# A change to a kernel

A Trainium2 kernel in raw Bass. Each change is traced through the code before it is run; then its result is given, and at the end why.

## The inputs

From the reference program:

~~~python
D_MODEL = 1024
BATCH = 1
SEQ = 128
DEPTH = 1
DEC_BATCH = 1
DEC_SEQ = 1024
PAST_LEN = 128
GRID_W = 64
D_MIX = D_MODEL
D_POOL = D_MIX // 2
POOL_WINDOWS = (2, 4, 8, 16)
POOL_GROUP = D_POOL // len(POOL_WINDOWS)
D_SSM = D_MIX - D_POOL
SSM_P = 16
SSM_G = D_SSM // SSM_P
SSM_N = 64
D_FF = 4 * D_MODEL
EPS = 1e-6
kernel_name = "hybrid_pool_s5_dit_prefix_step"
F32 = jnp.float32
_drawn_inputs = setup_inputs
def setup_inputs(seed: int = 0) -> dict:
    key = jax.random.key(seed)
    ks = iter(jax.random.split(key, 40))
    def nrm(shape, scale):
        return jax.random.normal(next(ks), shape, F32) * scale
    n_idx = jnp.arange(SSM_N, dtype=F32)
    return {
        "x_prompt": nrm((BATCH, SEQ, D_MODEL), 1.0),
        "x_sample": nrm((DEC_BATCH, DEC_SEQ, D_MODEL), 1.0),
        "state_ssm": nrm((DEC_BATCH, DEPTH, 2, SSM_G, SSM_N, 2), 0.3),
        "c": nrm((DEC_BATCH, D_MODEL), 1.0),
        "c_ctx": nrm((D_MODEL,), 1.0),
        "norm_mix": 1.0 + nrm((DEPTH, D_MODEL), 0.02),
        "norm_mlp": 1.0 + nrm((DEPTH, D_MODEL), 0.02),
        "w_ada": nrm((DEPTH, D_MODEL, 6 * D_MODEL), 0.5 * D_MODEL ** -0.5),
        "b_ada": nrm((DEPTH, 6 * D_MODEL), 0.02),
        "w_in": nrm((DEPTH, D_MODEL, D_MIX), D_MODEL ** -0.5),
        "w_out": nrm((DEPTH, D_MIX, D_MODEL), D_MIX ** -0.5),
        "pool_w": nrm((DEPTH, len(POOL_WINDOWS), POOL_GROUP, POOL_GROUP), POOL_GROUP ** -0.5),
        "pool_scale": 1.0 + nrm((DEPTH, D_POOL), 0.1),
        "ssm_a_re": -0.5 + nrm((DEPTH, 2, SSM_G, SSM_N), 0.01),
        "ssm_a_im": math.pi * n_idx + nrm((DEPTH, 2, SSM_G, SSM_N), 0.01),
        "ssm_log_dt": jax.random.uniform(next(ks), (DEPTH, 2, SSM_G), F32,
                                         math.log(1e-3), math.log(1e-1)),
        "ssm_b_re": nrm((DEPTH, 2, SSM_G, SSM_N, SSM_P), (0.5 / SSM_P) ** 0.5),
        "ssm_b_im": nrm((DEPTH, 2, SSM_G, SSM_N, SSM_P), (0.5 / SSM_P) ** 0.5),
        "ssm_c_re": nrm((DEPTH, 2, SSM_G, SSM_P, SSM_N), (0.5 / SSM_N) ** 0.5),
        "ssm_c_im": nrm((DEPTH, 2, SSM_G, SSM_P, SSM_N), (0.5 / SSM_N) ** 0.5),
        "ssm_d": nrm((DEPTH, SSM_G, SSM_P), 1.0),
        "ssm_w_glu": nrm((DEPTH, D_SSM, D_SSM), D_SSM ** -0.5),
        "w_mlp1": nrm((DEPTH, D_MODEL, D_FF), D_MODEL ** -0.5),
        "w_mlp2": nrm((DEPTH, D_FF, D_MODEL), D_FF ** -0.5),
        "norm_out": 1.0 + nrm((D_MODEL,), 0.02),
    }
def setup_inputs(seed=0):
    import zlib
    import numpy as np
    out = dict(_drawn_inputs(seed))
    spreads = {}
    factors = {'state_ssm': 4.738,
     'norm_mix': 3.119,
     'norm_mlp': 6.582,
     'pool_scale': 2.874,
     'ssm_a_re': 4.353,
     'ssm_c_re': 5.579,
     'ssm_c_im': 5.411,
     'norm_out': 2.856}
    for name, (base, spread) in spreads.items():
        noise = np.random.default_rng([zlib.crc32(name.encode()), seed]).standard_normal(out[name].shape)
        drawn = base * np.exp(spread * noise) if base else spread * noise
        out[name] = __import__('jax').numpy.asarray(drawn.astype(out[name].dtype))
    for name, factor in factors.items():
        out[name] = (out[name] * factor).astype(out[name].dtype)
    return out
~~~

## The kernel

This version passes the check below. Parts that the changes do not touch are left out, as marked.

~~~python
import concourse.bass as bass
from concourse import mybir
F32 = mybir.dt.float32
F32R = mybir.dt.float32r
ALU = mybir.AluOpType
ACT = mybir.ActivationFunctionType
P = 128
D = 1024
KB = D // P
LAT, CTX = 1024, 128
T = LAT + CTX
TT = T // P
TG = 384
NG = T // TG
L = 8
CL, CC = LAT // L, CTX // L
CH = CL + CC
G, N, SP = 32, 64, 16
Q = 2 * G
DFF = 4 * D
FC = 256
# ... lines 22 to 26 left out
PITCH = GW + 8
PADDED = 31 * PITCH + 8
CPAD = CTX + 16
KBYTE = 1024
RESERVED = 16 * KBYTE + 128
def build(nc, x_prompt, x_sample, state_ssm, c, c_ctx, norm_mix, norm_mlp, w_ada, b_ada, w_in, w_out, pool_w,
          pool_scale, ssm_a_re, ssm_a_im, ssm_log_dt, ssm_b_re, ssm_b_im, ssm_c_re, ssm_c_im, ssm_d,
          ssm_w_glu, w_mlp1, w_mlp2, norm_out, inv_count, y_prompt, y_sample, new_state):
    V, S, PE, GP = nc.vector, nc.scalar, nc.tensor, nc.gpsimd
    def at(name, shape, offset, dt=F32):
        return nc.alloc_sbuf_tensor_at(name, list(shape), dt, offset=offset)
    R_X, R_W, R_RAW, R_A, R_U, R_P, R_S, R_C = (RESERVED + k * 512 for k in (0, 144, 208, 240, 304, 340, 376, 395))
    XH = at("x_hi", [P, KB, T], R_X, F32R)
    XL = at("x_lo", [P, KB, T], R_X + 36 * KBYTE, F32R)
# ... lines 41 to 52 stand in the diff
    BY = at("b_im_re", [P, Q, SP], R_P + 4 * KBYTE)
    ROW0 = at("ada_row0", [2, 512], R_P + 8 * KBYTE)
    BIAS0 = at("ada_bias0", [1, 2048], R_P + 10 * KBYTE)
    small = [R_U]
# ... lines 57 to 63 left out
    LDT = tiny("log_dt", [Q, 1])
    DT = tiny("dt", [Q, 1])
# ... lines 66 to 77 left out
    PR = at("pow_re", [P, L + 1, Q], R_C + 4096)
    PI = at("pow_im", [P, L + 1, Q], R_C + 6400)
    ID = at("identity", [P, P], R_C + 8704)
    AQ = at("a8_im_signed", [P, Q], R_C + 9216)
    FIN = at("ctx_final", [P, Q], R_C + 9472)
    ADA = [at(f"ada_cols{i}", [P, 2, KB], R_C + 9728 + 64 * i) for i in range(4)]
# ... lines 84 to 87 left out
    STAT = [at(f"stat{i}", [P, TT], R_S + 8192 + 64 * i) for i in range(3)]
    H = at("states", [P, 2, G, CH], R_X)
    CA = at("from_state", [P, Q, P], R_X + 36 * KBYTE)
    ROW2 = at("ada_row2", [2, 512], R_X + 68 * KBYTE)
# ... lines 92 to 101 stand in the diff
    KK = at("kernels", [SP, G, 15, SP], R_A)
    CT = at("ca_tmp", [P, G, SP], R_A + 30 * KBYTE)
# ... lines 104 to 110 stand in the diff
    YR = at("y_rows", [P, 4, T], o3)
    YH = at("y_hi", [P, 4, TG], o3 + 18 * KBYTE, F32R)
    YL = at("y_lo", [P, 4, TG], o3 + 24 * KBYTE, F32R)
    MP = at("pooled_rows", [P, 4, TG], o3 + 30 * KBYTE)
    SZ = [at(f"sigmoid{i}", [P, TG], o3 + 36 * KBYTE + 1536 * i) for i in range(2)]
    SO = at("ssm_out", [P, TG], o3 + 39 * KBYTE)
    GB = at("gate_b", [P, 2, D], R_C)
    FH = at("f_hi", [P, 2, T], o3, F32R)
    FL = at("f_lo", [P, 2, T], o3 + 9 * KBYTE, F32R)
    RL = [at(f"relu{i}", [P, TG], o3 + 18 * KBYTE + 1536 * i) for i in range(2)]
    FT = [at(f"f_tmp{i}", [P, TG], o3 + 21 * KBYTE + 1536 * i) for i in range(2)]
    BT = [at(f"gated{i}", [P, 512], o3 + 24 * KBYTE + 2048 * i) for i in range(4)]
    HT1 = [at(f"h1_tile{i}", [P, KB, P], o3 + 24 * KBYTE + i * 4 * KBYTE) for i in range(2)]
    XN = [at(f"xn_tile{i}", [P, D], o3 + 32 * KBYTE + i * 4 * KBYTE) for i in range(2)]
    NO = at("norm_out_b", [P, D], o3 + 32 * KBYTE)
    SQ = at("square_dump", [P, D], o3 + 36 * KBYTE)
    SQ1 = at("square_dump1", [P, D], o3 + 8 * KBYTE)
    BT3 = [at(f"gated3_{i}", [P, 512], o3 + 2048 * i) for i in range(4)]
    BANK = [nc.alloc_psum_tensor(f"bank{i}", [P, 512], F32) for i in range(8)]
    def scratch(name, shape):
        return nc.dram_tensor(name, shape, F32, kind="Internal").ap()
# ... lines 132 to 149 stand in the diff
    FIRST_GLU = FIRST_ADA2 + N_ADA2
    FIRST_OUT = FIRST_GLU + N_GLU
    FIRST_MLP = FIRST_OUT + N_OUT
    raw_in = [s.raw0, s.raw1, s.raw2, s.raw3]
    PARTS = [1, 0, 2, 3, 4, 5]
    def raw_landed(eng, n):
        eng.wait_ge(raw_in[n % 4], 16 * (n // 4 + 1))
# ... lines 157 to 162 left out
    xs_v = x_sample[0].rearrange("(c j) d -> c j d", j=L)
    xp_v = x_prompt[0].rearrange("(c j) d -> j c d", j=L)
    ys_v = y_sample[0].rearrange("(c j) d -> c j d", j=L)
    yp_v = y_prompt[0].rearrange("(c j) d -> j c d", j=L)
    A_STRAIGHT = 96
    B_STRAIGHT = 72
# ... lines 169 to 183 stand in the diff
        then(copy(ctx(a_, 0, CTX), POOL[:, gi, LAT:T]))
        first, last = 8 * PITCH + 8, (8 + ROWS - 1) * PITCH + 8 + GW
        for st in range(gi + 1):
            back, ahead = (1, 0) if st == 0 else (1 << (st - 1), 1 << (st - 1))
            ext = w // 2 - (1 << st)
            lo, hi = first - ext, last + ext
            then(tt(b_[:, lo:hi], a_[:, lo - back:hi - back], a_[:, lo + ahead:hi + ahead], ALU.add))
            then(tt(ctx(b_, -ext, CTX + ext), ctx(a_, -ext - back, CTX + ext - back),
                    ctx(a_, -ext + ahead, CTX + ext + ahead), ALU.add))
            a_, b_ = b_, a_
        sums = a_
        for st in range(gi + 1):
            back, ahead = (1, 0) if st == 0 else (1 << (st - 1), 1 << (st - 1))
            ext = w // 2 - (1 << st)
# ... lines 198 to 209 stand in the diff
        return ap.rearrange("p (j c) -> p j c", c=CL)
    uds = [s.ud_w0, s.ud_w1, s.ud_w2, s.ud_w3]
    @block.sync
    def _(sp):
        def free(n):
# ... lines 215 to 217 left out
            if m < FIRST_IN:
                sp.wait_ge(s.ada_used, m + 1)
            elif m < FIRST_ADA2:
                sp.wait_ge(s.w_split, m - FIRST_IN + 1)
            elif m < FIRST_GLU:
                sp.wait_ge(s.ada_used, N_ADA0 + m - FIRST_ADA2 + 1)
            else:
                sp.wait_ge(s.w_split, N_IN + m - FIRST_GLU + 1)
        def load(n, dst, src):
            free(n)
            sp.dma_start(dst, src).then_inc(raw_in[n % 4], 16)
# ... lines 229 to 238 left out
        sp.wait_ge(s.wbt, 2 * L)
        for half in range(2):
            sp.wait_ge(uds[2 * half], 16)
            sp.wait_ge(uds[2 * half + 1], 16)
            g0 = 16 * half
            ud = UD[g0 * SP:(g0 + 16) * SP, :].rearrange("(g p) t -> p g t", p=SP)
            for j in range(L):
                dst = U[j * SP:(j + 1) * SP, g0:g0 + 16, :]
                sp.dma_start(dst[:, :, 0:CL], ud[:, :, j * CL:(j + 1) * CL]).then_inc(s.u_in0 if half == 0 else s.u_in1, 16)
                sp.dma_start(dst[:, :, CL:CH], ud[:, :, LAT + j * CC:LAT + (j + 1) * CC])\
                  .then_inc(s.u_in0 if half == 0 else s.u_in1, 16)
        sp.wait_ge(s.mm_act, 24)
# ... lines 251 to 256 stand in the diff
        for i in range(N_GLU):
            n = FIRST_GLU + i
            load(n, RAW[n % 4][:].rearrange("p (k f) -> p k f", k=2), glu_v[:, 2 * i:2 * i + 2, :])
# ... lines 260 to 262 left out
        sp.wait_ge(s.ev_act, 84)
        yd = YD.rearrange("(g p) t -> p g t", p=SP)
        for j in range(L):
            src = Y[j * SP:(j + 1) * SP, :, :]
            sp.dma_start(yd[:, :, j * CL:(j + 1) * CL], src[:, :, 0:CL]).then_inc(s.yd_w, 16)
            sp.dma_start(yd[:, :, LAT + j * CC:LAT + (j + 1) * CC], src[:, :, CL:CH]).then_inc(s.yd_w, 16)
        sp.wait_ge(s.yd_w, 16 * 16)
        yds = YD.rearrange("(k p) t -> p k t", p=P)
        for g, q in enumerate((s.yr0, s.yr1, s.yr2)):
            sp.dma_start(YR[:, :, g * TG:(g + 1) * TG], yds[:, :, g * TG:(g + 1) * TG]).then_inc(q, 16)
        sp.wait_ge(s.fin_ready, 1)
        sp.dma_start(new_state[0, 0].rearrange("d g n r -> (d g) (n r)"), ST[:].rearrange("q n r -> q (n r)")).then_inc(s.fin_out, 16)
        sp.wait_ge(s.md_w0, 16 * 6)
        sp.wait_ge(s.md_w1, 16 * 6)
        mds = MD.rearrange("(k p) t -> p k t", p=P)
        for g in range(NG):
            if g:
                sp.wait_ge(s.mix_pool, g)
            sp.dma_start(MP[:], mds[:, :, g * TG:(g + 1) * TG]).then_inc(s.mp_in, 16)
            if g == 0:
                sp.dma_start(ACC[:, 0:L, :], xs_v).then_inc(s.acc_in, 16)
                for j in range(L):
                    sp.dma_start(ACC[j * CC:(j + 1) * CC, L, :], xp_v[j]).then_inc(s.acc_in, 16)
# ... lines 286 to 288 left out
        with sp.Fori(0, NFC) as ch:
            for i in range(4):
                n = FIRST_MLP + i
                sp.wait_ge(s.w_split, ch * 4 + (N_IN + n - 4 - FIRST_GLU + 1))
                if i < 2:
                    dst, src = RAW[n % 4][:].rearrange("p (k f) -> p k f", k=4), w1_v[:, 4 * i:4 * i + 4, bass.ds(ch * FC, FC)]
                else:
                    dst, src = RAW[n % 4][:], w_mlp2[0, bass.ds(ch * FC + (i - 2) * P, P), :]
                sp.dma_start(dst, src).then_inc(raw_in[n % 4], 16)
        for t in range(TT):
            sp.wait_ge(s.y_final, t + 1)
            if t < L:
                sp.dma_start(ys_v[:, t, :], ACC[:, t, :]).then_inc(s.out_w, 16)
            else:
                for j in range(L):
                    sp.dma_start(yp_v[j], ACC[j * CC:(j + 1) * CC, t, :]).then_inc(s.out_w, 16)
        sp.wait_ge(s.out_w, 16 * (2 * L))
# ... lines 306 to 316 stand in the diff
                         channel_multiplier=1).then_inc(s.id_ready, 1)
        gp.wait_ge(s.id_ready, 1)
        GP.memset(SGN[0:N, :], -1.0).then_inc(s.sgn_ready, 1)
        gp.wait_ge(s.sgn_ready, 1)
        GP.memset(SGN[N:P, :], 1.0).then_inc(s.sgn_ready, 1)
# ... lines 322 to 349 stand in the diff
        for d in range(2):
            for j in range(L):
                e = j + 1 if d == 0 else L - j
                q0 = d * G
                out = CA[:, q0:q0 + G, j * SP:(j + 1) * SP]
                pr = PR[:, e, q0:q0 + G].unsqueeze(2).to_broadcast([P, G, SP])
                pi = PI[:, e, q0:q0 + G].unsqueeze(2).to_broadcast([P, G, SP])
                if n:
                    gp.wait_ge(s.ca_ready, n)
                GP.tensor_tensor(out, C1[:, q0:q0 + G, :], pr, ALU.mult).then_inc(s.ca, 1)
                gp.wait_ge(s.ca, 2 * n + 1)
                GP.tensor_tensor(CT[:], C2[:, q0:q0 + G, :], pi, ALU.mult).then_inc(s.ca, 1)
                n += 1
                gp.wait_ge(s.ca, 2 * n)
                GP.tensor_tensor(out, out, CT[:], ALU.add).then_inc(s.ca_ready, 1)
# ... lines 365 to 380 stand in the diff
            o_ = i % 18
            gp.wait_ge(s.ev_dve, i + 1)
            a = ACC[:, o_ // 2, (o_ % 2) * 512:(o_ % 2) * 512 + 512]
            if i:
                gp.wait_ge(s.acc, i)
            GP.tensor_tensor(a, a, BT3[i % 4][:], ALU.add).then_inc(s.acc, 1)
        gp.wait_ge(s.ev_dve, B_STRAIGHT)
        gp.dma_start(GB[:].rearrange("p a d -> p (a d)"), GD[1].rearrange("a d -> (a d)").partition_broadcast(P)).then_inc(s.gb_in, 16)
        gp.wait_ge(s.tr, 2 * TT)
        gp.dma_start(NO[:], norm_out.partition_broadcast(P)).then_inc(s.no_in, 16)
        with gp.Fori(0, NFC) as ch:
            for i in range(18):
                gp.wait_ge(s.ev_dve, ch * 18 + (B_STRAIGHT + i + 1))
                gp.wait_ge(s.acc, ch * 18 + (B_STRAIGHT + i))
                a = ACC[:, i // 2, (i % 2) * 512:(i % 2) * 512 + 512]
                GP.tensor_tensor(a, a, BT[i % 4][:], ALU.add).then_inc(s.acc, 1)
    @block.scalar
    def _(act):
        for i, (v, n) in enumerate(((c[0], 8), (c_ctx, 8), (norm_mix[0], 8), (norm_mlp[0], 8), (pool_scale[0], 4))):
            act.dma_start(VEC[8 * i:8 * i + n, :], v.rearrange("(k p) -> k p", p=P)).then_inc(s.vec_in, 16)
        act.dma_start(LDT[:], ssm_log_dt[0].rearrange("d g -> (d g)").unsqueeze(1)).then_inc(s.dtab_in, 16)
        act.dma_start(AR[:], ssm_a_re[0].rearrange("d g n -> (d g) n")).then_inc(s.dtab_in, 16)
        act.dma_start(AI[:], ssm_a_im[0].rearrange("d g n -> (d g) n")).then_inc(s.dtab_in, 16)
# ... lines 404 to 406 left out
        for dst, top, bot in ((BX, ssm_b_re, ssm_b_im), (BY, ssm_b_im, ssm_b_re)):
# ... lines 408 to 418 left out
        def stats(t, src, dump, base):
            S.activation(dump, src, ACT.Square, accum_out=STAT[0][:, t:t + 1]).then_inc(s.sq, 1)
            act.wait_ge(s.sq, base + t + 1)
            S.activation(STAT[1][:, t:t + 1], STAT[0][:, t:t + 1], ACT.Sqrt, bias=EPSB[:], scale=1.0 / D).then_inc(s.root, 1)
        def affine(t, ht, ada, base):
            cond = 0 if t < L else 1
            act.wait_ge(s.tr, base + t + 1)
            if base + t >= 2:
                act.wait_ge(s.h_lo, base + t - 1)
# ... lines 428 to 434 left out
        def split_hi(w, n):
            raw_landed(act, n)
            if w < N_IN:
                if w >= 2:
                    act.wait_ge(s.mm_act, 3 * (w - 1))
            elif w < N_IN + 4:
                act.wait_ge(s.mm_act, 84)
                if w == N_IN + 2:
                    act.wait_ge(s.fin_out, 16)
            elif w < N_IN + 6:
                act.wait_ge(s.mm_act, A_STRAIGHT)
            else:
# ... lines 447 to 455 stand in the diff
                act.wait_ge(s.ada_mm, part + 1)
                if n_row:
                    act.wait_ge(s.ada_cols, n_row)
                S.activation(ROW0[:], BANK[2 * part + hf][0:2, :], ACT.Copy).then_inc(s.row_ready, 1)
                n_row += 1
        for t in range(TT):
# ... lines 462 to 471 stand in the diff
        uds = [s.ud_w0, s.ud_w1, s.ud_w2, s.ud_w3]
        a = 0
        for mb in range(KB):
            for g in range(NG):
                act.wait_ge(s.mm_act, a + 1)
                src = BANK[a % 4][:, 0:TG]
                if mb < 4:
                    if a == 0:
                        act.wait_ge(s.tabs, 4)
                    dst = POOL[:, mb, :]
                    dl = dst[:, 0:LAT].rearrange("p (c j) -> p j c", j=L)
                    if g < 2:
                        S.activation(dl[:, 3 * g:3 * g + 3, :], src.rearrange("p (j c) -> p j c", c=CL), ACT.Copy).then_inc(s.ev_act, 1)
                    else:
                        S.activation(dl[:, 6:8, :], src[:, 0:256].rearrange("p (j c) -> p j c", c=CL), ACT.Copy).then_inc(s.acts, 1)
                        S.activation(dst[:, LAT:T].rearrange("p (c j) -> p j c", j=L),
                                     src[:, 256:384].rearrange("p (j c) -> p j c", c=CC), ACT.Copy).then_inc(s.ev_act, 1)
                else:
# ... lines 490 to 496 stand in the diff
                act.wait_ge(s.ev_act, a)
                act.dma_start(UD[(mb - 4) * P:(mb - 3) * P, :], PROJ[mb % 2][:]).then_inc(uds[mb - 4], 16)
            if mb == 4:
# ... lines 500 to 505 left out
        act.wait_ge(s.mm_act, 24)
        for b in range(32):
            g0, d = 2 * (b // 2), b % 2
            act.wait_ge(s.mm_act, a + 1)
            src = BANK[a % 4][:, 0:2 * CH].rearrange("p (g c) -> p g c", g=2)
            hs = H[:, d, g0:g0 + 2, :]
            fin = FIN[:, d * G + g0:d * G + g0 + 2].unsqueeze(2)
            if d == 0:
                S.activation(hs[:, :, 1:CL], src[:, :, 0:CL - 1], ACT.Copy).then_inc(s.acts, 1)
                S.activation(hs[:, :, CL + 1:CH], src[:, :, CL:CH - 1], ACT.Copy).then_inc(s.acts, 1)
                S.activation(fin, src[:, :, CH - 1:CH], ACT.Copy).then_inc(s.ev_act, 1)
            else:
                S.activation(hs[:, :, CL - 1:0:-1], src[:, :, 1:CL], ACT.Copy).then_inc(s.acts, 1)
                S.activation(hs[:, :, CH - 1:CL:-1], src[:, :, CL + 1:CH], ACT.Copy).then_inc(s.acts, 1)
                S.activation(fin, src[:, :, CL:CL + 1], ACT.Copy).then_inc(s.ev_act, 1)
            a += 1
        for b in range(8):
            act.wait_ge(s.c_mm, b + 1)
            src = BANK[6 + b % 2]
# ... lines 525 to 528 left out
        act.dma_start(BIAS2[:], b_ada[:, 2 * D:2 * D + 512]).then_inc(s.bias2_in, 16)
        for k in range(8):
            part, hf = k // 2, k % 2
            act.wait_ge(s.ada_mm, 3 + k)
            if k < 7:
                act.dma_start(BIAS2[:], b_ada[:, 2 * D + 512 * (k + 1):2 * D + 512 * (k + 2)]).then_inc(s.bias2_in, 16)
            if k in (1, 2, 7):
                act.wait_ge(s.gates_w, {1: 16, 2: 32, 7: 48}[k])
            S.activation(ROW2[:], BANK[4 + k % 2][0:2, :], ACT.Copy).then_inc(s.row_ready, 1)
            if part in (0, 3):
                act.wait_ge(s.row_ready, 5 + k)
                act.dma_start(GD[part // 3, :, hf * 512:hf * 512 + 512], ROW2[:]).then_inc(s.gates_w, 16)
            else:
                act.wait_ge(s.ada_cols, 3 + k)
                cols = BANK[7][:, 64 + 8 * (k % 4):72 + 8 * (k % 4)].rearrange("p (k a) -> p a k", a=2)
                dst = ADA[3 if part == 1 else 2][:, :, 4 * hf:4 * hf + 4]
                S.activation(dst, cols, ACT.Copy).then_inc(s.acts, 1)
        act.wait_ge(uds[2], 16)
        mdw = [s.md_w0, s.md_w1]
        def map_out(i, a):
            gi, g = i // NG, i % NG
            act.wait_ge(s.mm_act, a + 1)
            if i >= 2:
                act.wait_ge(mdw[i % 2], 16 * (i // 2))
# ... lines 553 to 568 stand in the diff
            S.activation(Y[:, 2 * b:2 * b + 2, :].rearrange("p g c -> p (g c)"), BANK[a % 4][:, 0:2 * CH], ACT.Gelu_apprx_tanh)\
             .then_inc(s.ev_act, 1)
            a += 1
        for w in range(2):
            split_hi(N_IN + w, FIRST_GLU + w)
        for g, q in enumerate((s.yr0, s.yr1, s.yr2)):
            act.wait_ge(q, 16)
            if g:
                act.wait_ge(s.mm_act, 84 + 4 * g)
# ... lines 578 to 580 left out
            for m in range(4):
                act.wait_ge(s.mm_act, a + 1)
                if a - 84 >= 2:
                    act.wait_ge(s.so, a - 84 - 1)
                S.activation(SZ[a % 2][:], BANK[a % 4][:, 0:TG], ACT.Sigmoid).then_inc(s.ev_act, 1)
# ... lines 586 to 629 left out
    def _(dve):
        count = [0]
        def then(ins):
            count[0] += 1
            ins.then_inc(s.dve, 1)
            dve.wait_ge(s.dve, count[0])
        tt, ts, stt = V.tensor_tensor, V.tensor_scalar, V.scalar_tensor_tensor
# ... lines 637 to 703 left out
        def to_state(d, j0):
            q0 = d * G
            for j in range(j0, j0 + 4):
# ... lines 707 to 714 left out
                tt(out, out, TW[j % 2][:], ALU.add).then_inc(s.wbt, 1)
                dve.wait_ge(s.wbt, d * L + j + 1)
        def normed(t, src, dst, base):
            dve.wait_ge(s.root, base + t + 1)
            then(V.reciprocal(STAT[2][:, t:t + 1], STAT[1][:, t:t + 1]))
            ts(dst, src, STAT[2][:, t:t + 1], None, ALU.mult).then_inc(s.xn, 1)
        def affine(t, ht, ada, base):
            cond = 0 if t < L else 1
            dve.wait_ge(s.tr, base + t + 1)
            if base + t >= 2:
                dve.wait_ge(s.h_lo, base + t - 1)
            for k in range(4):
                ts(ht[t % 2][:, k, :], turn_banks(t, 6 if base else 2)[0][:, k * P:(k + 1) * P], ADA[ada][:, cond, k:k + 1],
                   ADA[ada + 1][:, cond, k:k + 1], ALU.mult, ALU.add).then_inc(s.aff_d, 1)
        def round_lo(t, ht, base):
            dve.wait_ge(s.h_hi, base + t + 1)
            tt(XL[:, :, t * P:(t + 1) * P], ht[t % 2][:], XH[:, :, t * P:(t + 1) * P].bitcast(F32), ALU.subtract).then_inc(s.h_lo, 1)
        def split_lo(w, n):
            dve.wait_ge(s.w_hi, w + 1)
            tt(WL[w_slot(w)][:], RAW[n % 4][:], WH[w_slot(w)][:].bitcast(F32), ALU.subtract).then_inc(s.w_split, 1)
        def ada_scale(dst, cols, norm, hf):
# ... lines 736 to 743 stand in the diff
            if k < 2:
                ada_scale(ADA[0], cols, 16, k)
            else:
                then(V.tensor_copy(ADA[1][:, :, 4 * (k - 2):4 * (k - 2) + 4], cols))
# ... lines 748 to 755 stand in the diff
                split_lo(t, FIRST_IN + t)
        for w in range(2, N_IN):
# ... lines 758 to 822 stand in the diff
        dve.wait_ge(s.fin_mm, 1)
        dve.wait_ge(s.h0_mm, 1)
        V.tensor_copy(ST[:], BANK[6][0:Q, 0:P].rearrange("q (r n) -> q n r", r=2)).then_inc(s.fin_ready, 1)
# ... lines 826 to 828 left out
        for g in range(NG):
            cols = slice(g * TG, (g + 1) * TG)
            dve.wait_ge(s.y_split_hi, g + 1)
            tt(YL[:], YR[:, :, cols], YH[:].bitcast(F32), ALU.subtract).then_inc(s.y_split, 1)
            dve.wait_ge(s.mix_hi, g + 1)
            tt(XL[:, 0:4, cols], MP[:], XH[:, 0:4, cols].bitcast(F32), ALU.subtract).then_inc(s.mix_pool, 1)
            for m in range(4):
                dve.wait_ge(s.ev_act, 84 + a + 1)
# ... lines 837 to 841 left out
                tt(XL[:, 4 + m, cols], SO[:], XH[:, 4 + m, cols].bitcast(F32), ALU.subtract).then_inc(s.mix_ready, 1)
# ... lines 843 to 919 left out
    def _(pe):
# ... lines 921 to 937 left out
        pe.wait_ge(s.sgn_ready, 3)
        for part in range(2):
# ... lines 940 to 945 left out
            if part == 0:
                pe.wait_ge(s.tabs, 3)
                for i in range(4):
                    last = PE.transpose(BANK[6][:, i * Q:(i + 1) * Q], TAB[:, i, :], ID[0:Q, 0:Q])
# ... lines 950 to 955 left out
        def turn_tile(t, src, base):
            pe.wait_ge(s.xn, base + t + 1)
            if t >= 2:
                pe.wait_ge(s.aff_d, 4 * (base + t - 1))
                pe.wait_ge(s.aff_a, 4 * (base + t - 1))
            for k in range(KB):
# ... lines 962 to 968 stand in the diff
                pe.wait_ge(s.ev_act, a - 3)
            else:
                pe.wait_ge(s.row_ready, a + 1)
        for mb in range(KB):
# ... lines 973 to 975 left out
            for g in range(NG):
                if mb == 0:
                    pe.wait_ge(s.h_lo, 3 * (g + 1))
# ... lines 979 to 982 left out
                last.then_inc(s.mm_act, 1)
                a += 1
            if mb == 4:
                pe.wait_ge(s.wbt, 16)
# ... lines 987 to 992 left out
        for b in range(32):
            g0, d = 2 * (b // 2), b % 2
# ... lines 995 to 1015 left out
        for part in range(4):
# ... lines 1017 to 1029 left out
            for hf in range(2):
                pe.wait_ge(s.bias2_in, 16 * (2 * part + hf + 1))
# ... lines 1032 to 1043 left out
        def channel_map(i, a):
            gi, g = i // NG, i % NG
            bank_free(a)
            pe.wait_ge(s.pooled, gi + 1)
            out, src = BANK[a % 4], POOL[:, gi, :]
            lat = src[:, 0:LAT].rearrange("p (c j) -> p j c", j=L)
            if g < 2:
                last = mm(lat_j3(out[:, 0:TG]), PWS[:, gi, :], lat[:, 3 * g:3 * g + 3, :], start=True, stop=True)
            else:
                mm(lat_j3(out[:, 0:256]), PWS[:, gi, :], lat[:, 6:8, :], start=True, stop=True)
                last = mm(out[:, 256:384].rearrange("p (j c) -> p j c", c=CC), PWS[:, gi, :],
# ... lines 1055 to 1061 stand in the diff
        pe.wait_ge(s.dd_ready, 1)
        for b in range(16):
            if b >= 2:
                pe.wait_ge(s.kk_ready, b - 1)
            else:
                pe.wait_ge(s.acts, 72)
            for i in range(2):
                g = 2 * b + i
                o = BANK[6 + b % 2][0:SP, i * 240:(i + 1) * 240]
                mm(o[:, 0:112], B1[:, G + g, :], CA[:, G + g, SP:P], start=(i == 0), stop=False, skip_group_check=True)
                mm(o[:, 112:128], B1[:, G + g, :], C1[:, G + g, :], start=False, stop=False, skip_group_check=True)
                mm(o[:, 112:128], B1[:, g, :], C1[:, g, :], start=False, stop=False, skip_group_check=True)
# ... lines 1074 to 1086 stand in the diff
                o = BANK[a % 4][:, i * CH:(i + 1) * CH]
                mm(o, LOC[:, g, :], U[:, g, :], start=True, stop=False, skip_group_check=True)
                mm(o, CA[:, g, :], H[:, 0, g, :], start=False, stop=False, skip_group_check=True)
                mm(o[:, 0:CL], CA[:, G + g, :], H[:, 1, g, CL - 1::-1], start=False, stop=True, skip_group_check=True)
                last = mm(o[:, CL:CH], CA[:, G + g, :], H[:, 1, g, CH - 1:CL - 1:-1], start=False, stop=True,
# ... lines 1092 to 1097 stand in the diff
            pe.wait_ge(s.y_split, g + 1)
            for m in range(4):
                bank_free(a)
                for k in range(4):
# ... lines 1102 to 1104 left out
                last.then_inc(s.mm_act, 1)
                a += 1
        def out_pair(b, t):
            for n in range(2):
# ... lines 1109 to 1113 left out
                if o_ < 4:
                    pe.wait_ge(s.ev_act, A_STRAIGHT - 3 + o_)
                else:
                    pe.wait_ge(s.ev_dve, o_ - 3)
# ... lines 1118 to 1199 left out
~~~

## The check

Each version is built for the chip and then run in the instruction-level simulator with its race detector on. The run must end, and the outputs must be finite and agree with the reference within bounds. A version can fail by a data race, a semaphore race, a deadlock, NaN or inf, wrong values, a read of memory that it has not written, or a refusal by the build. The simulator fills memory that was never written with NaN and refuses most reads of bytes that still belong to an earlier tile.

## Change 1, to the kernel above

~~~diff
--- before.py
+++ after.py
@@ -41,12 +41,12 @@
     WH = [at(f"w_hi{i}", [P, 1024], R_W + i * 8 * KBYTE, F32R) for i in range(4)]
     WL = [at(f"w_lo{i}", [P, 1024], R_W + i * 8 * KBYTE + 4 * KBYTE, F32R) for i in range(4)]
     RAW = [at(f"raw{i}", [P, 1024], R_RAW + i * 4 * KBYTE) for i in range(4)]
-    XS = [at(f"x_tile{i}", [P, D], R_W + 16 * KBYTE + i * 4 * KBYTE) for i in range(2)]
+    XS = [at(f"x_tile{i}", [P, D], R_W + (16 + 4 * i) * KBYTE if i < 2 else R_A + 4 * (i - 1) * KBYTE) for i in range(TT)]
     B2 = at("b_bar_turned", [P, Q, SP], R_W + 24 * KBYTE)
     WB = at("to_state", [P, Q, P], R_A)
     SQ0 = at("square_dump0", [P, D], R_A)
     HT0 = [at(f"h_tile{i}", [P, KB, P], R_S + i * 4 * KBYTE) for i in range(2)]
-    PROJ = [at(f"proj{i}", [P, T], R_S + i * 4608) for i in range(2)]
+    PROJ = [at(f"proj{i}", [P, T], R_U + 9 * KBYTE + i * 4608) for i in range(2)]
     POOL = at("pool_in", [P, 4, T], R_P)
     U = at("u_chunks", [P, G, CH], R_U)
     BX = at("b_re_im", [P, Q, SP], R_P)
@@ -92,10 +92,12 @@
     BIAS2 = at("ada_bias2", [1, 512], R_X + 70 * KBYTE)
     C1 = at("c_signed", [P, Q, SP], R_W)
     C2 = at("c_turned", [P, Q, SP], R_W + 4 * KBYTE)
-    PAD = [at(f"padded{i}", [P, PADDED + CPAD], R_W + 8 * KBYTE + i * 9536) for i in range(2)]
+    PAD = [at(f"padded{i}", [P, PADDED + CPAD], o) for i, o in enumerate((R_W + 16 * KBYTE, R_S))]
+    TP, TQ = (at(f"pair_{n}", [P, 2, 8, CH // 2], R_W + k * KBYTE) for n, k in (("p", 8), ("q", 13)))
     LOC = at("local", [P, G, P], R_W + 8 * KBYTE)
     o = R_W + 8 * KBYTE + 2 * 9536
     PS_, QS_, RS_ = (at(f"step_{n}", [P, 2, Q], o + 512 * k) for k, n in enumerate("pqr"))
+    A2R, A2I = (at(f"a16_{n}", [P, Q], o + 4608 + 256 * k) for k, n in enumerate(("re", "im_signed")))
     DD = at("d_diag", [SP, G, SP], o + 1536)
     ST = at("state_rows", [Q, N, 2], o + 1536 + 2048)
     STR = at("state_rows_split", [Q, 2, N], o + 1536 + 2560)
@@ -104,7 +106,7 @@
     EST = [at(f"pooled{i}", [P, TG], R_S + i * 1536) for i in range(2)]
     CS = at("c_rows", [P, 8, 3, N], R_X + 36 * KBYTE)
     PWS = at("pool_w_sb", [P, 4, P], R_S + 3072)
-    INV = at("inv_count_b", [P, T], R_S + 5120)
+    INV = at("inv_count_b", [P, T], R_W + 16 * KBYTE + 9536)
     Y = at("y_chunks", [P, G, CH], R_P)
     ACC = at("acc", [P, TT, D], R_A)
     o3 = R_A + 36 * KBYTE
@@ -132,18 +134,19 @@
     UD, YD, MD = scratch("u_rows", (512, T)), scratch("ssm_rows", (512, T)), scratch("pool_rows", (512, T))
     GD = scratch("gates", (2, 2, D))
     names = ["raw0", "raw1", "raw2", "raw3", "ada_used", "w_hi", "w_split", "mm_act", "mm_dve", "ev_act",
-             "ev_dve", "vec_in", "dtab_in", "b_in", "bias0_in", "xt0", "xt1", "id_ready", "id_zero", "sgn_ready",
+             "ev_dve", "vec_in", "dtab_in", "b_in", "bias0_in", "xt0", "xt1", "xt2", "xt3", "xt4", "xt5", "xt6", "xt7", "xt8", "id_ready", "id_zero", "sgn_ready",
              "dve", "pe_small", "col_ready", "silu_done", "ada_mm", "row_ready", "ada_cols",
              "tab_dt", "tab_e", "tab_th", "tab_sin", "wbt", "wbt_mm", "wb_ready", "sq", "root", "xn", "tr", "aff_d", "aff_a",
              "h_hi", "h_lo", "ud_w0", "ud_w1", "ud_w2", "ud_w3", "u_in0", "u_in1", "st_in",
              "cs_in", "inv_in", "dd_in", "dd_ready", "c_mm", "c_ready", "h0_mm", "h_init", "pad_zero", "pooled",
-             "ca", "ca_ready", "sc_p", "sc_r", "sc_h", "cx_r", "cx_h", "gates_w", "bias2_in", "pw_in",
+             "ca", "ca_ready", "sc_p", "sc_r", "sc_h", "cx_h", "gates_w", "bias2_in", "pw_in",
              "md_w0", "md_w1", "kk_mm", "kk_ready", "loc_in", "yd_w", "yr0", "yr1", "yr2", "mp_in",
              "y_split_hi", "y_split", "so", "mix_hi", "mix_pool", "mix_ready", "gb_in",
-             "acc_in", "acc", "gp", "f_ready", "fin_mm", "fin_ready", "fin_out", "no_in", "y_final",
+             "acc_in", "acc", "filled", "f_ready", "fin_mm", "fin_ready", "fin_out", "no_in", "y_final",
              "out_w", "acts", "tabs", "ada0", "sqr"]
     sem = {n: nc.alloc_semaphore(n) for n in names}
     s = type("Sems", (), sem)
+    x_in = [s.xt0, s.xt1, s.xt2, s.xt3, s.xt4, s.xt5, s.xt6, s.xt7, s.xt8]
     N_ADA0, N_IN, N_ADA2, N_GLU, N_OUT = 16, 8, 32, 2, 8
     FIRST_IN = N_ADA0
     FIRST_ADA2 = FIRST_IN + N_IN
@@ -169,15 +172,15 @@
     def turn_banks(t, odd):
         return (BANK[4], BANK[5]) if t % 2 == 0 else (BANK[odd], BANK[odd + 1])
     LAG = 3
-    DVE_WINDOWS = 3
     def grid(buf, r0, r1, shift=0):
         o = (r0 + 8) * PITCH + 8
         return buf[:, o:o + (r1 - r0) * PITCH].rearrange("p (r c) -> p r c", c=PITCH)[:, :, shift:shift + GW]
     def ctx(buf, lo, hi):
         return buf[:, PADDED + 8 + lo:PADDED + 8 + hi]
-    def pool_window(eng, tt, then, copy, gi):
+    def pool_window(dve, tt, then, copy, gi):
         w = 2 << gi
-        eng.wait_ge(s.pad_zero, 2 * gi + 2)
+        dve.wait_ge(s.pad_zero, 2 * gi + 2)
+        dve.wait_ge(s.ev_act, 3 * gi + 3)
         a_, b_ = PAD
         lat_in = POOL[:, gi, 0:LAT].rearrange("p (r c) -> p r c", c=GW)
         then(copy(grid(a_, 0, ROWS), lat_in))
@@ -198,12 +201,12 @@
             then(tt(grid(b_, -ext, ROWS + ext), grid(a_, -ext - back, ROWS + ext - back),
                     grid(a_, -ext + ahead, ROWS + ext + ahead), ALU.add))
             a_, b_ = b_, a_
-        eng.wait_ge(s.inv_in, 16 * (gi + 1))
+        dve.wait_ge(s.inv_in, 16 * (gi + 1))
         then(tt(grid(a_, 0, ROWS), grid(a_, 0, ROWS), INV[:, 0:LAT].rearrange("p (r c) -> p r c", c=GW), ALU.mult))
         then(tt(ctx(sums, 0, CTX), ctx(sums, 0, CTX), INV[:, LAT:T], ALU.mult))
         then(tt(lat_in, grid(a_, 0, ROWS), lat_in, ALU.subtract))
         tt(POOL[:, gi, LAT:T], ctx(sums, 0, CTX), POOL[:, gi, LAT:T], ALU.subtract).then_inc(s.pooled, 1)
-        eng.wait_ge(s.pooled, gi + 1)
+        dve.wait_ge(s.pooled, gi + 1)
     block = nc.Block()
     block.__enter__()
     def lat_j3(ap):
@@ -251,6 +254,7 @@
         sp.dma_start(ST[:].rearrange("q n r -> q (n r)"), state_ssm[0, 0].rearrange("d g n r -> (d g) (n r)")).then_inc(s.st_in, 16)
         for k, src in enumerate((ssm_c_re, ssm_c_im, ssm_c_re)):
             sp.dma_start(CS[:, :, k, :], src[0].rearrange("d (b g) p n -> (g p) (d b) n", g=8)).then_inc(s.cs_in, 16)
+        sp.wait_ge(s.pooled, 4)
         sp.dma_start(DD[:].rearrange("p g c -> p (g c)"), ssm_d[0].rearrange("g p -> (g p)").partition_broadcast(SP)).then_inc(s.dd_in, 16)
         for i in range(4, N_ADA2):
             load_ada(FIRST_ADA2 + i, N_ADA0 + i)
@@ -306,11 +310,6 @@
         sp.wait_ge(s.fin_out, 16)
     @block.gpsimd
     def _(gp):
-        steps = [0]
-        def gp_then(inst):
-            steps[0] += 1
-            inst.then_inc(s.gp, 1)
-            gp.wait_ge(s.gp, steps[0])
         GP.memset(ID[:], 0.0).then_inc(s.id_zero, 1)
         gp.wait_ge(s.id_zero, 1)
         GP.affine_select(out=ID[:], in_=ID[:], compare_op=ALU.not_equal, fill=1.0, base=0, pattern=[[-1, P]],
@@ -322,28 +321,23 @@
         gp.wait_ge(s.sgn_ready, 2)
         GP.memset(ONE[:], 1.0).then_inc(s.sgn_ready, 1)
         for t in range(TT):
-            if t >= 2:
-                gp.wait_ge(s.tr, t - 1)
-            q = s.xt0 if t % 2 == 0 else s.xt1
             if t < L:
-                gp.dma_start(XS[t % 2][:], xs_v[:, t, :]).then_inc(q, 16)
+                gp.dma_start(XS[t][:], xs_v[:, t, :]).then_inc(x_in[t], 16)
             else:
                 for j in range(L):
-                    gp.dma_start(XS[t % 2][j * CC:(j + 1) * CC, :], xp_v[j]).then_inc(q, 16)
+                    gp.dma_start(XS[t][j * CC:(j + 1) * CC, :], xp_v[j]).then_inc(x_in[t], 16)
         def window_setup(gi):
             if gi:
                 gp.wait_ge(s.pooled, gi)
             for i in range(2):
                 GP.memset(PAD[i][:], 0.0).then_inc(s.pad_zero, 1)
                 gp.wait_ge(s.pad_zero, 2 * gi + i + 1)
-            if gi == 0:
-                for q in uds:
-                    gp.wait_ge(q, 16)
-                gp.dma_start(PWS[:], pool_w[0].rearrange("i c d -> c i d")).then_inc(s.pw_in, 16)
             gp.dma_start(INV[:], inv_count[gi].partition_broadcast(P)).then_inc(s.inv_in, 16)
-        gp.wait_ge(s.mm_act, 24)
-        for gi in range(DVE_WINDOWS):
+        gp.wait_ge(s.wbt, 2 * L)
+        for gi in range(4):
             window_setup(gi)
+        gp.wait_ge(s.pooled, 4)
+        gp.dma_start(PWS[:], pool_w[0].rearrange("i c d -> c i d")).then_inc(s.pw_in, 16)
         gp.wait_ge(s.mm_act, 56)
         gp.wait_ge(s.c_ready, 16)
         n = 0
@@ -365,16 +359,13 @@
         gp.wait_ge(s.ca_ready, 2 * L)
         gp.wait_ge(s.dd_in, 16)
         GP.tensor_tensor(DD[:], DD[:], ID[0:SP, 0:SP].unsqueeze(1).to_broadcast([SP, G, SP]), ALU.mult).then_inc(s.dd_ready, 1)
-        for gi in range(DVE_WINDOWS, 4):
-            window_setup(gi)
-            pool_window(gp, GP.tensor_tensor, gp_then, GP.tensor_copy, gi)
         gp.wait_ge(s.kk_ready, 16)
-        gp.wait_ge(s.pooled, 4)
+        gp.wait_ge(s.filled, 4)
         kv = KK[:].rearrange("p g e c -> p g (e c)")
         for j in range(L):
             gp.dma_start(LOC[j * SP:(j + 1) * SP, :, :], kv[:, :, (L - 1 - j) * SP:(L - 1 - j) * SP + P]).then_inc(s.loc_in, 16)
         gp.wait_ge(s.gates_w, 16 * 2 * 2)
-        gp.wait_ge(s.sc_h, CL - 1)
+        gp.wait_ge(s.cx_h, 1)
         gp.dma_start(GB[:].rearrange("p a d -> p (a d)"), GD[0].rearrange("a d -> (a d)").partition_broadcast(P)).then_inc(s.gb_in, 16)
         gp.wait_ge(s.acc_in, 16 * (L + 1))
         for i in range(B_STRAIGHT):
@@ -447,9 +438,9 @@
                 act.wait_ge(s.mm_dve, 18 * ((w - N_IN - 4) // 2))
             S.activation(WH[w_slot(w)][:], RAW[n % 4][:], ACT.Copy).then_inc(s.w_hi, 1)
         act.wait_ge(s.tabs, 2)
-        for t in range(2):
-            act.wait_ge(s.xt0 if t % 2 == 0 else s.xt1, 16)
-            stats(t, XS[t % 2][:], HT0[t % 2][:].rearrange("p k c -> p (k c)"), 0)
+        for t in range(TT):
+            act.wait_ge(x_in[t], 16 if t < L else 16 * L)
+            stats(t, XS[t][:], SQ0[:], 0)
         n_row = 0
         for part in range(2):
             for hf in range(2):
@@ -462,10 +453,6 @@
             if t == 0:
                 act.wait_ge(s.ada0, 1)
             affine(t, HT0, 0, 0)
-            if t + 2 < TT:
-                u = t + 2
-                act.wait_ge(s.xt0 if u % 2 == 0 else s.xt1, 16 * (u // 2 + 1) if u < L else 16 * (L // 2 + L))
-                stats(u, XS[u % 2][:], SQ0[:], 0)
             round_hi(t, HT0, 0)
             if t < 2:
                 split_hi(t, FIRST_IN + t)
@@ -490,7 +477,7 @@
                     if mb >= 6:
                         act.wait_ge(uds[mb - 6], 16)
                     if a == 12:
-                        act.wait_ge(s.h_lo, TT)
+                        act.wait_ge(s.wbt, 2 * L)
                     S.activation(PROJ[mb % 2][:, g * TG:(g + 1) * TG], src, ACT.Copy).then_inc(s.ev_act, 1)
                 a += 1
             if mb >= 4:
@@ -553,16 +540,13 @@
             S.activation(EST[i % 2][:], BANK[a % 4][:, 0:TG], ACT.Copy, scale=COL[:, 32 + gi:33 + gi]).then_inc(s.ev_act, 1)
             act.wait_ge(s.ev_act, a + 1)
             act.dma_start(MD[gi * P:(gi + 1) * P, g * TG:(g + 1) * TG], EST[i % 2][:]).then_inc(mdw[i % 2], 16)
-        for i in range(DVE_WINDOWS * NG):
+        for i in range(4 * NG):
             map_out(i, a)
             a += 1
         for b in range(16):
             act.wait_ge(s.kk_mm, b + 1)
             S.activation(KK[:, 2 * b:2 * b + 2].rearrange("p g e c -> p (g e c)"), BANK[6 + b % 2][0:SP, 0:480], ACT.Copy)\
              .then_inc(s.kk_ready, 1)
-        for i in range(DVE_WINDOWS * NG, 12):
-            map_out(i, a)
-            a += 1
         act.wait_ge(s.mm_act, 68)
         for b in range(16):
             act.wait_ge(s.mm_act, a + 1)
@@ -736,8 +720,8 @@
             for cond in range(2):
                 then(stt(dst[:, cond, 4 * hf:4 * hf + 4], cols[:, cond, :], 1.0,
                          COL[:, norm + 4 * hf:norm + 4 * hf + 4], ALU.add, ALU.mult))
-        normed(0, XS[0][:], XS[0][:], 0)
-        normed(1, XS[1][:], XS[1][:], 0)
+        for t in range(TT):
+            normed(t, XS[t][:], XS[t][:], 0)
         dve.wait_ge(s.ada_cols, 4)
         for k in range(4):
             cols = BANK[7][:, 64 + 8 * k:72 + 8 * k].rearrange("p (k a) -> p a k", a=2)
@@ -748,8 +732,6 @@
         V.tensor_copy(AQ[:], PI[:, L, :]).then_inc(s.ada0, 1)
         dve.wait_ge(s.ada0, 1)
         for t in range(TT):
-            if t >= 1 and t + 1 < TT:
-                normed(t + 1, XS[(t + 1) % 2][:], XS[(t + 1) % 2][:], 0)
             affine(t, HT0, 0, 0)
             round_lo(t, HT0, 0)
             if t < 2:
@@ -758,65 +740,80 @@
             if w < 6:
                 to_state((w - 2) // 2, w % 2 * 4)
             split_lo(w, FIRST_IN + w)
+            if w >= 5:
+                pool_window(dve, tt, then, V.tensor_copy, w - 5)
+        pool_window(dve, tt, then, V.tensor_copy, 3)
         then(ts(AQ[N:P, :], PI[N:P, L, :], -1.0, None, ALU.mult))
         dve.wait_ge(s.st_in, 16)
         V.tensor_copy(STR[:], ST[:].rearrange("q n r -> q r n")).then_inc(s.h0_mm, 1)
-        pool_window(dve, tt, then, V.tensor_copy, 0)
         dve.wait_ge(s.mm_act, 24)
         dve.wait_ge(s.pe_small, 3)
         h0 = BANK[6][:, 0:Q]
         for d in range(2):
             V.tensor_copy(H[:, d, :, 0], h0[:, d * G:(d + 1) * G]).then_inc(s.h_init, 1)
+        then(tt(A2R[:], PR[:, L, :], PR[:, L, :], ALU.mult))
+        then(tt(A2I[:], PI[:, L, :], PI[:, L, :], ALU.mult))
+        then(tt(A2R[:], A2R[:], A2I[:], ALU.subtract))
+        then(tt(A2I[:], PR[:, L, :], AQ[:], ALU.mult))
+        then(ts(A2I[:], A2I[:], 2.0, None, ALU.mult))
+        def chunk_step(g0, src, dst):
+            gs = slice(g0, g0 + 8)
+            n = dst.stop - dst.start
+            n = (n + 1) // 2
+            s_, d_ = H[:, :, gs, src], H[:, :, gs, dst]
+            p_, q_ = TP[:, :, :, 0:n], TQ[:, :, :, 0:n]
+            ar = PR[:, L, :].rearrange("p (d g) -> p d g", d=2)[:, :, gs].unsqueeze(3).to_broadcast([P, 2, 8, n])
+            ai = AQ[:].rearrange("p (d g) -> p d g", d=2)[:, :, gs].unsqueeze(3).to_broadcast([P, 2, 8, n])
+            then(tt(p_, s_, ar, ALU.mult))
+            then(tt(q_[0:N], s_[N:P], ai[N:P], ALU.mult))
+            then(tt(q_[N:P], s_[0:N], ai[0:N], ALU.mult))
+            then(tt(d_, d_, p_, ALU.add))
+            return tt(d_, d_, q_, ALU.add)
+        for k in range(4):
+            dve.wait_ge(s.ev_act, 24 + 8 * (k + 1))
+            then(chunk_step(8 * k, slice(1, CH - 2, 2), slice(2, CH, 2)))
         for d in range(2):
             V.memset(H[:, d, :, CL], 0.0).then_inc(s.h_init, 1)
-        for gi in range(1, DVE_WINDOWS):
-            pool_window(dve, tt, then, V.tensor_copy, gi)
-        dve.wait_ge(s.ev_act, 56)
         dve.wait_ge(s.h_init, 4)
         row = 2 * G * CH
-        lat = [bass.AP(H, p0 * row, [[row, n], [0, 1], [CH, Q], [1, CL]]) for p0, n in ((0, P), (0, N), (N, N))]
-        both = [bass.AP(H, p0 * row, [[row, n], [CL, 2], [CH, Q], [1, CC]]) for p0, n in ((0, P), (0, N), (N, N))]
+        lat = [bass.AP(H, p0 * row, [[row, n], [0, 1], [CH, Q], [2, CL // 2]]) for p0, n in ((0, P), (0, N), (N, N))]
+        both = [bass.AP(H, p0 * row, [[row, n], [CL, 2], [CH, Q], [2, CC // 2]]) for p0, n in ((0, P), (0, N), (N, N))]
         def at_slot(v, i):
             return v[:, :, :, bass.ds(i, 1)] if not isinstance(i, int) else v[:, :, :, i:i + 1]
-        def products(v, i, n):
+        def step(v, i, n):
             full, top, bot = v
             if not isinstance(i, int) or i:
                 dve.wait_ge(s.sc_h, i)
-            ar = PR[:, L, :].unsqueeze(1).to_broadcast([P, n, Q]).unsqueeze(3)
-            ai = AQ[:].unsqueeze(1).to_broadcast([P, n, Q]).unsqueeze(3)
+            ar = A2R[:].unsqueeze(1).to_broadcast([P, n, Q]).unsqueeze(3)
+            ai = A2I[:].unsqueeze(1).to_broadcast([P, n, Q]).unsqueeze(3)
             tt(PS_[:, 0:n].unsqueeze(3), at_slot(full, i), ar, ALU.mult).then_inc(s.sc_p, 1)
             tt(QS_[0:N, 0:n].unsqueeze(3), at_slot(bot, i), ai[N:P], ALU.mult).then_inc(s.sc_p, 1)
             tt(QS_[N:P, 0:n].unsqueeze(3), at_slot(top, i), ai[0:N], ALU.mult).then_inc(s.sc_p, 1)
-        def step(v, i, n):
-            products(v, i, n)
-            dst = at_slot(v[0], i + 1)
+            dst = at_slot(full, i + 1)
             dve.wait_ge(s.sc_p, i * 3 + 1)
             tt(RS_[:, 0:n].unsqueeze(3), PS_[:, 0:n].unsqueeze(3), dst, ALU.add).then_inc(s.sc_r, 1)
             dve.wait_ge(s.sc_p, i * 3 + 3)
             dve.wait_ge(s.sc_r, i + 1)
             tt(dst, RS_[:, 0:n].unsqueeze(3), QS_[:, 0:n].unsqueeze(3), ALU.add).then_inc(s.sc_h, 1)
-        step(both, 0, 2)
-        half = (CC - 2) // 2
-        with dve.Fori(1, half + 2, half) as i:
-            for k in range(half):
-                step(both, i + k, 2)
-        i = CC - 1
-        products(both, i, 2)
-        dve.wait_ge(s.sc_p, i * 3 + 3)
-        dst = at_slot(lat[0], i + 1)
-        tt(RS_[:, 0:1].unsqueeze(3), PS_[:, 0:1].unsqueeze(3), dst, ALU.add).then_inc(s.sc_r, 1)
-        tt(RS_[:, 1], PS_[:, 1], FIN[:], ALU.add).then_inc(s.cx_r, 1)
-        dve.wait_ge(s.sc_r, i + 1)
-        tt(dst, RS_[:, 0:1].unsqueeze(3), QS_[:, 0:1].unsqueeze(3), ALU.add).then_inc(s.sc_h, 1)
-        dve.wait_ge(s.cx_r, 1)
-        tt(FIN[:], RS_[:, 1], QS_[:, 1], ALU.add).then_inc(s.cx_h, 1)
-        unroll = 12
-        rounds = (CL - 1 - CC) // unroll
-        with dve.Fori(CC, CC + (rounds - 1) * unroll + 1, unroll) as i:
+        for i in range(CC // 2 - 1):
+            step(both, i, 2)
+        unroll = 14
+        rounds = (CL - CC) // 2 // unroll
+        with dve.Fori(CC // 2 - 1, CC // 2 - 1 + (rounds - 1) * unroll + 1, unroll) as i:
             for k in range(unroll):
                 step(lat, i + k, 1)
-        for i in range(CC + rounds * unroll, CL - 1):
-            step(lat, i, 1)
+        dve.wait_ge(s.sc_h, CL // 2 - 1)
+        for k in range(4):
+            chunk_step(8 * k, slice(0, CH - 1, 2), slice(1, CH, 2)).then_inc(s.filled, 1)
+            dve.wait_ge(s.filled, k + 1)
+        end = H[:, :, :, CH - 1]
+        ps, qs = (b[:, 0].rearrange("p (d g) -> p d g", d=2) for b in (PS_, QS_))
+        fin, arv, aqv = (v.rearrange("p (d g) -> p d g", d=2) for v in (FIN[:], PR[:, L, :], AQ[:]))
+        then(tt(ps, end, arv, ALU.mult))
+        then(tt(qs[0:N], end[N:P], aqv[N:P], ALU.mult))
+        then(tt(qs[N:P], end[0:N], aqv[0:N], ALU.mult))
+        then(tt(fin, fin, ps, ALU.add))
+        tt(fin, fin, qs, ALU.add).then_inc(s.cx_h, 1)
         dve.wait_ge(s.acts, 4 + 64 + 4)
         for cond in range(2):
             then(stt(ADA[2][:, cond, :], ADA[2][:, cond, :], 1.0, COL[:, 24:32], ALU.add, ALU.mult))
@@ -962,7 +959,7 @@
                 last = PE.transpose(turn_banks(t, 6 if base else 2)[k // 4][:, (k % 4) * P:(k % 4 + 1) * P], src[:, k * P:(k + 1) * P], ID[:])
             last.then_inc(s.tr, 1)
         for t in range(TT):
-            turn_tile(t, XS[t % 2], 0)
+            turn_tile(t, XS[t], 0)
         a = 0
         def bank_free(a):
             if a >= 4:
@@ -1055,7 +1052,7 @@
                           src[:, LAT:T].rearrange("p (c j) -> p j c", j=L), start=True, stop=True)
             last.then_inc(s.mm_act, 1)
         pe.wait_ge(s.pw_in, 16)
-        for i in range(DVE_WINDOWS * NG):
+        for i in range(4 * NG):
             channel_map(i, a)
             a += 1
         pe.wait_ge(s.ca_ready, 16)
@@ -1074,13 +1071,9 @@
                 mm(o[:, 112:128], ID[0:SP, 0:SP], DD[:, g, :], start=False, stop=True, skip_group_check=True)
                 last = mm(o[:, 128:240], B1[:, g, :], CA[:, g, 0:112], start=False, stop=True, skip_group_check=True)
             last.then_inc(s.kk_mm, 1)
-        for i in range(DVE_WINDOWS * NG, 12):
-            channel_map(i, a)
-            a += 1
         pe.wait_ge(s.loc_in, 16 * L)
-        pe.wait_ge(s.sc_h, CL - 1)
-        pe.wait_ge(s.cx_h, 1)
         for b in range(16):
+            pe.wait_ge(s.filled, b // 4 + 1)
             bank_free(a)
             for i in range(2):
                 g = 2 * b + i
@@ -1092,6 +1085,7 @@
                           skip_group_check=True)
             last.then_inc(s.mm_act, 1)
             a += 1
+        pe.wait_ge(s.cx_h, 1)
         PE.transpose(BANK[6][0:Q, 0:P], FIN[:], ID[:]).then_inc(s.fin_mm, 1)
         pe.wait_ge(s.w_split, N_IN + 2)
         for g in range(NG):
~~~

### Trace

1. The hunks in order.
- XS grows from 2 tiles to 9 (two in R_W, seven in R_A). PROJ moves from R_S to R_U+9K.
- PAD0 goes to R_W+16K, PAD1 to R_S, INV to R_W+16K+9536. TP, TQ, A2R and A2I are new.
- Semaphores: xt2..xt8 and `filled` added, `cx_r` and `gp` removed.
- `pool_window` always runs on DVE and gains `ev_act` waits. SP waits `pooled` 4 before DD.
- GpSimd drops its `tr` waits, starts windows at `wbt` 16, loads PWS after `pooled` 4, gates LOC on `filled` 4 and GB on `cx_h`.
- ACT does all stats first, its a==12 wait changes, and it evacuates 12 maps before KK.
- DVE norms all tiles first, runs windows inside the w loop, and replaces the scan by a two-chunk scan. PE waits `filled` per block and `cx_h` before the FIN transpose.

2. Map, relative to RESERVED: R_X 0, R_W 72K, R_RAW 104K, R_A 120K, R_U 152K, R_P 170K, R_S 188K, R_C 197.5K. XS[2] starts at R_A+4K and XS[8] ends at R_A+32K = R_U. SQ0 holds R_A+0..4K. No overlap inside this set.

3. Does WB (R_A, 32K) overwrite a live XS or SQ0? `to_state` starts after nine `affine`/`round_lo` trips, so after `tr` 9 (PE reads done). DVE also waited `root` 9, which follows the last square. XS[0] and XS[1] lie in weight slot 2. `split_hi` waits `mm_act` 3*(w-1), the spacing of two alternating slots for w<8, consistent with B2 living in slot 3. `w_slot` itself is left out.

4. XS semaphores: one per tile, 16 for t<8 and 128 for t=8 (`16 * L`, eight DMAs). No two tiles share a counter. Deadlock? ACT's stats wait `tabs` 2, then only `x_in` and `sq`; DVE's `normed` waits `root`; the rows come afterwards and need no DVE result that waits on them. This closes.

5. PROJ occupies R_U+9K..18K, exactly U's groups 16..31 (each group 144*4 = 576 B, 16 groups = 9K). U half 1 is written after `uds[2]` and `uds[3]`, and half 0 already required `uds[0]` and `uds[1]`, so all PROJ reads have landed. The small tables in R_U are used by `to_state`; ACT waits `wbt` 16 at a==12. PE's block after `wbt` 16 is left out, so whether it reads R_U cannot be settled; nothing printed says it does.

6. Can `wbt` 16 be reached? The last `to_state` precedes `split_lo(5)` and needs `split_lo(4)`, hence `w_hi` 5 and `mm_act` 9. Block 4 on PE needs `w_split` 5. Window 0 follows `split_lo(5)` and needs `ev_act` 3 and GpSimd, which waits only `wbt`. Block 6 needs `w_split` 7, after window 0. No cycle.

7. Windows. PADDED+CPAD = 2240+144 = 2384 elements, 9536 B. PAD1 ends at R_S+9536, under 9728; it covers HT0 and STAT, both dead once `h_lo` is 9. PAD0 spans R_W+16384..25920 and INV 25920..30528. Both meet B2 (24576..28672), whose last printed use ends at `wbt` 16. Weight slots 0 and 1 end at R_W+16K, so removing the `mm_act` 24 wait exposes nothing there. ST starts at 30848, clear of INV.

8. INV meets PS_/QS_/RS_ (27264..28800) and DD (28800..30848). DVE touches the former after window 3, and SP's DD load waits `pooled` 4. PWS and EST share R_S with PAD1: PWS waits `pooled` 4, and EST follows maps that wait `pw_in`. POOL input: `ev_act` 3*gi+3 is the last copy of block gi, and ACT's earlier `acts` copy precedes it in its FIFO.

9. TP is R_W+8192..12800 and TQ 13312..17920. Slot 1 is dead after `mm_act` 24, which DVE waits; PAD0 is finished on DVE. A2R and A2I sit at 31872..32384, just behind STR and under 32768. LOC (8K..24K) waits `filled` 4, after the last TP/TQ use.

10. First `chunk_step`: src 1,3..141 and dst 2,4..142, n = (142+1)//2 = 71. Block k waits `ev_act` 32, 40, 48, 56, each eight banks = eight groups of both directions. Result: even slot += a·odd slot.

11. Slot 128 is a dst here and is read before its memset. Is it NaN? H covers XH exactly (36K each), and XH was fully written with finite rounded values; its PE reads ended by `mm_act` 24. The result is discarded by `V.memset(H[:, d, :, CL], 0.0)`, issued after `then` has waited. Nothing non-finite reaches a later value.

12. Scan: A2R = pr²−pi² and A2I = 2·pr·AQ with the sign kept. Steps i=0..6 take both sequences to slots 14 and 142. The loop starts at 7, 21, 35, 49 with 14 each, last i=62, dst index 63 = slot 126. Total 63 = `CL // 2 - 1`. Waits at i=7: `sc_h` 7, `sc_p` 22 and 24, `sc_r` 8; at 62: `sc_p` 187 and 189. These match three increments per step.

13. Second `chunk_step`: src 0..142, dst 1..143, n=72, the width of TP. Odd slots get b + a·even, the exact recurrence, including 129 from 128 = 0. FIN = FIN + a·H[143], with AQ's signs as before. Every intermediate write is waited on through `then`. Input pairs start at the same partition (64 with 64, 0 with 0), so the quadrant hazard that the Trainium skill's VectorE page describes does not arise.

14. PE now reaches `mm_act` 84 without `cx_h`. Can ACT overwrite PS_/QS_ (slot 3) or H[143] while FIN is computed? `split_hi` waits `fin_out` at w==N_IN+2; ST is in slot 3, so that wait is what guards the slot. XH is rewritten with MP, whose load follows `sp.wait_ge(s.fin_ready, 1)`. GB covers PR[L] at R_C+6144 and waits `cx_h` 1. All three close; the exact slot assignment remains unseen.

15. Counts: 24+32+12 = 68 banks still precede Y, `md_w0` and `md_w1` reach 96, and PE's `b // 4 + 1` matches groups 8k..8k+7. Y overwrites POOL only after `mm_act` 68.

16. Forecast: no fault follows from the printed lines. The riskiest new access is DVE's late read of H[143] and use of PS_/QS_ beside PE's `mm_act` 84, closed by `sp.wait_ge(s.fin_ready, 1)` and `act.wait_ge(s.fin_out, 16)`. Residual risk lies in unseen readers of R_U and in the read of slot 128 before its memset. A pass is expected.

Verdict before the run: it passes the check (chance of passing: 80 in 100).

### Result

The version read memory that it had not written, or went out of bounds.

~~~text
RuntimeError: Attempt to read data for sbuf tensor states_133 (id: 90) accessed memory that's potentially conflicting with
  - x_hi_49 (line 37, 
~~~

## Trying a fix

The message, cut after its first entry, says that a read through `states` touched bytes still owned by `x_hi`. H lies at R_X over XH. Its slot 0 is written by DVE, slots 1 to 127 and 129 to 143 by ACT, and slot 128 only by `V.memset(H[:, d, :, CL], 0.0)`. The change's first `chunk_step` has destination slots 2, 4 to 142, and `tt(d_, d_, p_, ALU.add)` reads slot 128 before that memset. Step 11 saw this read and excused it because the old values are finite, but ownership is refused whatever the values. The repair must write slot 128 before this read and still zero it afterwards, because the step adds a·H[127]. An extra memset before the loop does so without splitting the strided step. The second `chunk_step` reads slot 128 after its zeroing.

~~~diff
--- before.py
+++ after.py
@@ -770,4 +770,6 @@
             then(tt(d_, d_, p_, ALU.add))
             return tt(d_, d_, q_, ALU.add)
+        for d in range(2):
+            then(V.memset(H[:, d, :, CL], 0.0))
         for k in range(4):
             dve.wait_ge(s.ev_act, 24 + 8 * (k + 1))
~~~

Both memsets follow `mm_act` 24 and complete through `then` before any first-pass read. They share no slot with ACT's copies, so no new race is expected. `h_init` keeps its four increments, and the later memset still removes a·H[127] before the scan. The remaining risk is a reader in left-out lines, or a second fault behind this one in the windows, the R_U tables or the later reuse of slot 3. A pass is likely. Chance of passing: 77 in 100.

The patched version passed the check.

The pass confirms that the early read of slot 128 was the fault; the patched version was not run on a chip. The patch only quiets the check: the sum in slot 128 is zeroed as before. It adds two completed DVE memsets, and leaving slot 128 out of the first pass would also serve, so "The repair must write slot 128 before this read" is too strict. "slot 128 only by `V.memset(H[:, d, :, CL], 0.0)`" is false: the two adds of `chunk_step` write it too.

## Why change 1 failed

The rule comes from the check's statement: most reads of bytes that belong to an earlier tensor are refused, and here neither what they hold nor what becomes of the result excused the read. Before the change both memsets of slot CL and `dve.wait_ge(s.h_init, 4)` stood ahead of the first scan step, so the slot had been written under H's own name.

On a chip the old finite XH words would be summed into a slot that the later memset zeroes before any use, so by the code no harm follows; not run. For the result the new memset only satisfies the checker.

The trace in hindsight. Step 11 went wrong. It found the exact access, "Slot 128 is a dst here and is read before its memset", then asked only "Is it NaN?" and closed it because the result is discarded. The check as stated also refuses most reads of bytes that still belong to an earlier tile, and step 11 itself noted that H covers XH exactly. The slices `1:CL` and `CL + 1:CH`, the slot 0 copy and the place of the memset settle it before any run.

Step 16 listed this read as residual risk, yet forecast a pass.

To carry over. When a change adds or moves a read of a tensor that reuses another tensor's bytes, list every slot it reads, the destination of an in-place update included, and name the earlier write of each under that tensor's own name; a discarded result does not excuse the read in this simulator.
